# A change to a kernel

A Trainium2 kernel in raw Bass. Each change is traced through the code before it is run; then its result is given, and at the end why.

## The inputs

From the reference program:

~~~python
D_MODEL = 1024
BATCH = 1
SEQ = 2048
DEPTH = 1
HEAD_DIM = 64
ATTN_GROUPS = ((128, 1), (512, 4), (2048, 16))
N_ATTN_GROUPS = len(ATTN_GROUPS)
HEADS_PER_GROUP = 8
N_ATTN_HEADS = N_ATTN_GROUPS * HEADS_PER_GROUP
ATTN_OUT_WIDTH = HEADS_PER_GROUP * HEAD_DIM
QKV_WIDTH = 3 * N_ATTN_HEADS * HEAD_DIM
BLOCK = 128
REL_BUCKETS = 32
REL_MAX_DIST = 2048
SSM_WIDTH = D_MODEL // 2
SSM_GROUP = 16
SSM_GROUPS = SSM_WIDTH // SSM_GROUP
SSM_STATE = 64
IN_WIDTH = QKV_WIDTH + SSM_WIDTH + 2 * D_MODEL
N_EXPERTS = 32
TOP_K = 4
D_FF = D_MODEL
SWIGLU_LIMIT = 7.0
SWIGLU_ALPHA = 1.702
EPS = 1e-6
kernel_name = "hybrid_dilated_attn_s5_moe_block"
~~~

The reference program's inputs, by name, type and shape:

~~~text
x: float32 [1, 2048, 1024]
g_mix: float32 [1, 1024]
w_in: float32 [1, 1024, 7168]
q_gain: float32 [1, 3, 64]
k_gain: float32 [1, 3, 64]
rel_bias: float32 [32, 24]
ssm_a_re: float32 [1, 32, 64]
ssm_a_im: float32 [1, 32, 64]
ssm_log_dt: float32 [1, 32]
ssm_b_re: float32 [1, 32, 64, 16]
ssm_b_im: float32 [1, 32, 64, 16]
ssm_c_re: float32 [1, 32, 16, 64]
ssm_c_im: float32 [1, 32, 16, 64]
ssm_d: float32 [1, 512]
w_glu: float32 [1, 512, 512]
b_glu: float32 [1, 512]
w_attn_proj: float32 [1, 512, 1024]
w_ssm_proj: float32 [1, 512, 1024]
w_out: float32 [1, 1024, 1024]
g_ffn: float32 [1, 1024]
w_router: float32 [1, 1024, 32]
b_router: float32 [1, 32]
w_gate_up: float32 [1, 32, 1024, 2048]
b_gate_up: float32 [1, 32, 2048]
w_down: float32 [1, 32, 1024, 1024]
b_down: float32 [1, 32, 1024]
~~~

## The kernel

This version passes the check below. Parts that the changes do not touch are left out, as marked.

~~~python
from contextlib import ExitStack
import numpy as np
import concourse.bass as bass
from concourse import mybir
ALU = mybir.AluOpType
ACT = mybir.ActivationFunctionType
AX = mybir.AxisListType
F32 = mybir.dt.float32
F32R = mybir.dt.float32r
I32 = mybir.dt.int32
U32 = mybir.dt.uint32
ds = bass.ds
# ... lines 13 to 15 left out
S = 2048
NT = S // P
# ... lines 18 to 24 left out
CH = 512
NCH = S // CH
NBLK = CH // P
# ... lines 28 to 97 left out
def project(nc, x, g_row, w_in, ident, ssm, rel_bias, onehot, prm, tab_d, rows_d, rep_d, u_d, qkv_d, gate_d):
# ... lines 99 to 117 left out
    with ExitStack() as ctx:
# ... lines 119 to 158 left out
        before = [sum(k == Q for k in kinds[:n]) for n in range(len(kinds) + 1)]
# ... lines 160 to 164 left out
        with nc.Block() as block:
# ... lines 166 to 169 left out
            def _(sp):
# ... lines 171 to 180 left out
                def store(n):
# ... lines 182 to 184 left out
                    if kind == GATE:
                        f, c = divmod(t, NCH)
# ... lines 187 to 251 left out
            def _(pe):
                def turn(b):
                    pe.wait_ge(h_ready, b + 1)
                    for h in range(2):
                        if b:
                            pe.wait_ge(hl_ready, 2 * (b - 1) + h + 1)
                        for k in range(4):
                            last = pe.transpose(pt[h][:, k * P:(k + 1) * P],
                                                xt[b % XR][:, (4 * h + k) * P:(4 * h + k + 1) * P], ident[:, :])
                        last.then_inc(turned, 1)
                turn(0)
                for m, (kind, _, _) in enumerate(mats):
                    for t in range(NT):
                        n = m * NT + t
                        if m == 0 and t + 1 < NT:
                            turn(t + 1)
# ... lines 268 to 271 left out
                        for k in range(KD):
# ... lines 273 to 275 left out
                            if kind == GATE:
                                f, c = divmod(t, NCH)
# ... lines 278 to 1049 left out
                            turn_q(n + 1)
                        elif j == 2:
                            turn_k(n + 1)
                    if 0 <= step - 2 < NU:
                        turn_p(step - 2)
                    if 0 <= step - 3:
                        values(step - 3)
            @block.scalar
            def _(act):
                act.wait_ge(zeros, 2)
                def save_q(n):
                    act.wait_ge(q_turned, n + 1)
                    for e in range(2):
                        rows = slice(DH * e, DH * e + DH)
                        act.activation(qz[n % 2][rows, e:HG:2, :], qk[rows, :, :], ACT.Copy).then_inc(q_ready, 1)
                def probabilities(u):
                    n, j = divmod(u, PB)
                    off = first(n)
                    for e in range(2):
                        h = 2 * j + e
                        act.wait_ge(s_read, 2 * u + e + 1)
                        if e == 0 and u >= 3:
                            act.wait_ge(t_mm, u - 2)
                        act.activation(pp[u % 3][:, e, off:], sc[u % 3][:, e, off:], ACT.Exp, bias=ao[n % AO][:, h, DH:DH + 1],
                                       scale=-1.0, accum_out=ao[n % AO][:, h, DH + 1:DH + 2]).then_inc(p_ready, 1)
                def save_o(n):
                    act.wait_ge(pv_mm, PB * (n + 1))
                    act.activation(ao[n % AO][:, :, 0:DH], ob[n % 2][:, :].rearrange("p (h d) -> p h d", h=HG),
                                   ACT.Copy).then_inc(o_saved, 1)
                save_q(0)
                for u in range(NU):
                    n, j = divmod(u, PB)
                    probabilities(u)
                    if j == 0 and n + 1 < NBL:
                        save_q(n + 1)
                    if j == 3 and n:
                        save_o(n - 1)
                save_o(NBL - 1)
            @block.vector
            def _(dve):
                dve.wait_ge(gain_in, 64)
                dve.scalar_tensor_tensor(gains[1][:, :], gains[0][:, :], -(DH ** -0.5), gains[1][:, :], ALU.mult,
                                         ALU.mult).then_inc(gain_ready, 1)
                dve.wait_ge(gain_ready, 1)
                def save_k(n):
                    g = blocks[n][0]
                    dve.wait_ge(k_turned, n + 1)
                    dve.tensor_scalar(kT[n % 2][:, :, P:2 * P], qk[:, :, :], gains[1][:, g:g + 1], None,
                                      ALU.mult).then_inc(k_ready, 1)
                def add_bias(u):
                    n, j = divmod(u, PB)
                    off = first(n)
                    if j == 0 and blocks[n][0] != blocks[n - 1][0]:
                        dve.wait_ge(bias_in[blocks[n][0]], 16)
                    if j == 0 and n >= AO:
                        dve.wait_ge(ao_out[n % AO], 16 * (n // AO))
                    dve.wait_ge(s_mm, u + 1)
                    if u >= 3:
                        dve.wait_ge(p_ready, 2 * (u - 3) + 2)
                    for e in range(2):
                        h = 2 * j + e
                        dve.tensor_tensor_reduce(sc[u % 3][:, e, off:], sb[u % 3][:, e, off:],
                                                 bias[:, HG * blocks[n][0] + h, off:], 1.0, MASKED, ALU.add, ALU.min,
                                                 ao[n % AO][:, h, DH:DH + 1]).then_inc(s_read, 1)
                def save_p(u):
                    off = first(u // PB)
                    dve.wait_ge(t_mm, u + 1)
                    if u >= 3:
                        dve.wait_ge(pv_mm, u - 2)
                    dve.tensor_copy(ppT[u % 3][:, :, off:], tb[u % 2][:, :, off:]).then_inc(pt_ready, 1)
                save_k(0)
                for step in range(NU + 2):
                    n, j = divmod(step, PB)
                    if step < NU:
                        add_bias(step)
                    if j == 2 and n + 1 < NBL:
                        save_k(n + 1)
                    if step >= 2:
                        save_p(step - 2)
def mix(nc, ident, yT_d, att_d, gate_d, weights, b_glu, w_out, spare, mixed_d):
# ... lines 1130 to 1135 stand in the diff
        ring = [t_.sb(f"ring{r}", [P, 2, CH]) for r in range(GR)]
        gh, gl, wsh, wsl, wah, wal = weights
        bg = t_.sb("bg", [P, KA])
        a_at, c_at, m_at = KA * CH, KA * CH + 2 * NG * HG * RW, KA * CH + 2 * NG * HG * RW + 2 * AW
        y = spare[:, 0:a_at].rearrange("p (k n) -> p k n", k=KA)
        yh, yl, ah, al = ([t_.sb(f"{n}{z}", [P, KA, CH], F32R) for z in range(2)] for n in ("yh", "yl", "ah", "al"))
        sg = [t_.sb(f"sg{z}", [P, CH]) for z in range(2)]
        mx = [t_.sb(f"mx{r}", [P, CH]) for r in range(MR)]
        tb = [t_.sb(f"tb{z}", [P, CH]) for z in range(2)]
        a = [[spare[:, a_at + n * HG * RW:a_at + (n + 1) * HG * RW].rearrange("p (h w) -> p h w", h=HG)
              for n in range(z * NG, (z + 1) * NG)] for z in range(2)]
        low, den, rden = ([t_.sb(f"{n}{z}", [P, HG]) for z in range(2)] for n in ("low", "den", "rden"))
        dif, wgt, part = ([t_.sb(f"{n}{z}", [P, NG, HG]) for z in range(2)] for n in ("dif", "wgt", "part"))
        comb, (m1, m2) = ([spare[:, at + n * AW:at + (n + 1) * AW] for n in range(2)] for at in (c_at, m_at))
        pg = [t_.ps(f"g{z}") for z in range(2)]
        pt = [t_.ps(f"t{z}", (P, NFT, P)) for z in range(2)]
        po = [t_.ps(f"o{z}") for z in range(OB)]
        ring_in = [t_.sem(f"ring_in{r}") for r in range(GR)]
        a_in = [t_.sem(f"a_in{z}") for z in range(2)]
        mx_out = [t_.sem(f"mx_out{r}") for r in range(MR)]
        (bg_in, y_in, yh_ready, yl_ready, glu_mm, sig, gated, y2h_ready, y2l_ready, step, added,
         dif_ready, w_ready, combined, turned, ah_ready, al_ready, mm, weighed_a, weighed_b, mx_ready, wo_in) = t_.sems(
            "bg_in y_in yh_ready yl_ready glu_mm sig gated y2h_ready y2l_ready step added "
            "dif_ready w_ready combined turned ah_ready al_ready mm weighed_a weighed_b mx_ready wo_in")
        def flat(t):
            return t[:, :, :].rearrange("p k n -> p (k n)")
        with nc.Block() as block:
            @block.sync
            def _(sp):
                def load_gates(t):
                    c, o = divmod(t, NO)
                    r = t % GR
                    if t >= GR:
                        sp.wait_ge(weighed_a, t - GR + 1)
                        sp.wait_ge(weighed_b, t - GR + 1)
                    sp.dma_start(ring[r][:, :, :], gate_d[:, o:2 * NO:NO, c * CH:(c + 1) * CH]).then_inc(ring_in[r], 16)
                def load_y(c):
                    if c:
                        sp.wait_ge(y2l_ready, c)
                    sp.dma_start(y[:, :, :], yT_d[:, :, c * CH:(c + 1) * CH]).then_inc(y_in, 16)
                def load_att(n):
                    if n >= 2:
                        sp.wait_ge(combined, n - 1)
                    for g in range(NG):
                        sp.dma_start(a[n % 2][g][:, :, :].rearrange("p h w -> p (h w)"),
                                     att_d[g, n * P:(n + 1) * P, :]).then_inc(a_in[n % 2], 16)
                def store(t):
                    c, o = divmod(t, NO)
                    sp.wait_ge(mx_ready, t + 1)
                    sp.dma_start(mixed_d[:, o, c * CH:(c + 1) * CH], mx[t % MR][:, :]).then_inc(mx_out[t % MR], 16)
                load_y(0)
                load_att(0)
                load_att(1)
                sp.dma_start(bg[:, :], b_glu).then_inc(bg_in, 16)
                for n in range(2, NBLK + 2):
                    load_att(n)
                for t in range(GR):
                    load_gates(t)
                for c in range(NCH):
                    for o in range(NO):
                        t = c * NO + o
                        if o == 0 and c + 1 < NCH:
                            load_y(c + 1)
                        if t + GR < NCH * NO:
                            load_gates(t + GR)
                        if c == NCH - 1 and o < 4:
                            if o == 0:
                                sp.wait_ge(y2l_ready, NCH)
# ... lines 1204 to 1211 stand in the diff
                    sp.wait_ge(mx_out[r], 16 * len(range(r, NCH * NO, MR)))
            @block.tensor
            def _(pe):
                def turn(n):
                    pe.wait_ge(combined, n + 1)
                    if n >= 2:
                        pe.wait_ge(al_ready, n - 1)
                    for f in range(NFT):
                        last = pe.transpose(pt[n % 2][:, f, :], comb[n % 2][:, f * P:(f + 1) * P], ident[:, :])
                    last.then_inc(turned, 1)
                def glu(c, parts=range(KA)):
                    z = c % 2
                    pe.wait_ge(yl_ready, c + 1)
                    for f in parts:
                        if KA * c + f >= 2:
                            pe.wait_ge(sig, KA * c + f - 1)
                        for k in range(KA):
                            for w, x in ((gh, yh), (gh, yl), (gl, yh)):
                                last = pe.matmul(pg[f % 2][:, :], w[:, k, f * P:(f + 1) * P], x[z][:, k, :],
                                                 start=(k == 0 and w is gh and x is yh), stop=(k == KA - 1 and w is gl))
                        last.then_inc(glu_mm, 1)
                def product(c, o, j):
                    z, t = c % 2, c * NO + o
                    b = (2 * t + j) % OB
                    if t >= 2:
                        pe.wait_ge((weighed_b, weighed_a)[j], t - 1)
                    if o == 0:
                        pe.wait_ge(*((y2l_ready, c + 1), (al_ready, NBLK * c + NBLK))[j])
                    wh, wl, xh, xl = ((wsh, wsl, yh, yl), (wah, wal, ah, al))[j]
                    for k in range(KA):
                        for w, x in ((wh, xh), (wh, xl), (wl, xh)):
                            last = pe.matmul(po[b][:, :], w[:, k, o * P:(o + 1) * P], x[z][:, k, :],
                                             start=(k == 0 and w is wh and x is xh), stop=(k == KA - 1 and w is wl))
                    last.then_inc(mm, 1)
                glu(0, range(KA // 2))
                turn(0)
                glu(0, range(KA // 2, KA))
                turn(1)
                product(0, 0, 0)
                product(0, 1, 0)
                turn(2)
                turn(3)
                for c in range(NCH):
                    more = c + 1 < NCH
# ... lines 1256 to 1265 stand in the diff
                def split_y(c):
                    act.wait_ge(y_in, 16 * c + 16)
                    if c >= 2:
                        act.wait_ge(mm, 2 * NO * (c - 1))
                    act.activation(flat(yh[c % 2]), flat(y), ACT.Copy).then_inc(yh_ready, 1)
                def sigmoid(c, f):
                    act.wait_ge(glu_mm, KA * c + f + 1)
                    if KA * c + f >= 2:
                        act.wait_ge(gated, KA * c + f - 1)
                    act.activation(sg[f % 2][:, :], pg[f % 2][:, :], ACT.Sigmoid, bias=bg[:, f:f + 1]).then_inc(sig, 1)
                def split_gated(c):
                    act.wait_ge(gated, KA * c + KA)
                    act.activation(flat(yh[c % 2]), flat(y), ACT.Copy).then_inc(y2h_ready, 1)
                def weigh(n):
                    act.wait_ge(dif_ready, n + 1)
                    if n >= 2:
                        act.wait_ge(combined, n - 1)
                    act.activation(wgt[n % 2][:, :, :], dif[n % 2][:, :, :], ACT.Exp).then_inc(w_ready, 1)
                def save(n):
                    act.wait_ge(turned, n + 1)
                    act.activation(ah[n // NBLK % 2][:, :, n % NBLK * P:(n % NBLK + 1) * P], pt[n % 2][:, :, :],
                                   ACT.Copy).then_inc(ah_ready, 1)
                split_y(0)
                weigh(0)
                weigh(1)
                act.wait_ge(bg_in, 16)
                sigmoid(0, 0)
                sigmoid(0, 1)
                save(0)
                sigmoid(0, 2)
                sigmoid(0, 3)
                split_gated(0)
                save(1)
                weigh(2)
                weigh(3)
# ... lines 1301 to 1316 stand in the diff
                def split_y(c):
                    dve.wait_ge(yh_ready, c + 1)
                    tt(flat(yl[c % 2]), flat(y), flat(yh[c % 2]).bitcast(F32), ALU.subtract).then_inc(yl_ready, 1)
                def gate(c, f):
                    dve.wait_ge(sig, KA * c + f + 1)
                    tt(y[:, f, :], y[:, f, :], sg[f % 2][:, :], ALU.mult).then_inc(gated, 1)
                def split_gated(c):
                    dve.wait_ge(y2h_ready, c + 1)
                    tt(flat(yl[c % 2]), flat(y), flat(yh[c % 2]).bitcast(F32), ALU.subtract).then_inc(y2l_ready, 1)
                chain = Steps(dve, step)
                def compare(n):
                    z = n % 2
                    dve.wait_ge(a_in[z], 16 * NG * (n // 2) + 16 * NG)
                    m = [x[:, :, DH] for x in a[z]]
                    chain(tt(low[z][:, :], m[0], m[1], ALU.min))
                    chain(tt(low[z][:, :], low[z][:, :], m[2], ALU.min))
                    for g in range(NG):
                        last = tt(dif[z][:, g, :], low[z][:, :], m[g], ALU.subtract)
                    last.then_inc(dif_ready, 1)
                def combine(n):
                    z = n % 2
                    dve.wait_ge(w_ready, n + 1)
                    for g in range(NG):
                        last = tt(part[z][:, g, :], wgt[z][:, g, :], a[z][g][:, :, DH + 1], ALU.mult)
                    chain(last)
                    chain(tt(den[z][:, :], part[z][:, 0, :], part[z][:, 1, :], ALU.add))
                    chain(tt(den[z][:, :], den[z][:, :], part[z][:, 2, :], ALU.add))
                    chain(dve.reciprocal(rden[z][:, :], den[z][:, :]))
                    chain(tt(part[z][:, :, :], wgt[z][:, :, :], rden[z][:, :].unsqueeze(1).to_broadcast([P, NG, HG]),
                             ALU.mult))
                    def weighted(dst, g):
                        return tt(dst[:, :].rearrange("p (h d) -> p h d", h=HG), a[z][g][:, :, 0:DH],
                                  part[z][:, g, :].unsqueeze(2).to_broadcast([P, HG, DH]), ALU.mult)
                    weighted(m1, 0)
                    weighted(m2, 1)
                    if n >= 2:
                        dve.wait_ge(turned, n - 1)
                    chain(weighted(comb[z], 2))
                    tt(m1[:, :], m1[:, :], m2[:, :], ALU.add).then_inc(added, 1)
                    dve.wait_ge(added, n + 1)
                    tt(comb[z][:, :], comb[z][:, :], m1[:, :], ALU.add).then_inc(combined, 1)
                def save(n):
                    part_ = (slice(None), slice(None), slice(n % NBLK * P, (n % NBLK + 1) * P))
                    z = n // NBLK % 2
                    dve.wait_ge(ah_ready, n + 1)
                    tt(al[z][part_], pt[n % 2][:, :, :], ah[z][part_].bitcast(F32), ALU.subtract).then_inc(al_ready, 1)
                def weighed(t):
                    r = t % GR
                    dve.wait_ge(ring_in[r], 16 * (t // GR) + 16)
                    dve.wait_ge(mm, 2 * t + 1)
                    if t >= 2:
                        dve.wait_ge(mx_ready, t - 1)
                    tt(tb[t % 2][:, :], po[2 * t % OB][:, :], ring[r][:, 1, :], ALU.mult).then_inc(weighed_b, 1)
                    dve.wait_ge(mm, 2 * t + 2 if t else 3)
                    if t >= MR:
                        dve.wait_ge(mx_out[t % MR], 16 * (t // MR))
                    tt(mx[t % MR][:, :], po[(2 * t + 1) % OB][:, :], ring[r][:, 0, :], ALU.mult).then_inc(weighed_a, 1)
                split_y(0)
                compare(0)
                compare(1)
                combine(0)
                gate(0, 0)
                gate(0, 1)
                combine(1)
                gate(0, 2)
                gate(0, 3)
                save(0)
                split_gated(0)
                save(1)
                compare(2)
                compare(3)
                combine(2)
                combine(3)
                save(2)
                save(3)
# ... lines 1392 to 1409 stand in the diff
                for t in range(NCH * NO):
                    pool.wait_ge(weighed_b, t + 1)
                    pool.wait_ge(weighed_a, t + 1)
                    pool.tensor_tensor(mx[t % MR][:, :], mx[t % MR][:, :], tb[t % 2][:, :], ALU.add).then_inc(mx_ready, 1)
def route(nc, x, mixed_d, w, g_row, w_router, b_router, empty_slots, ident, upper, ones, acc_d, h2_d, slots_d,
          table_d):
    with ExitStack() as ctx:
        t_ = Tools(nc, ctx, "rt")
        wh, wl = (t_.sb(n, [P, KD, D], F32R) for n in ("wh", "wl"))
        mh, ml = ([t_.sb(f"{n}{z}", [P, D], F32R) for z in range(2)] for n in ("mh", "ml"))
        gb = t_.sb("gb", [P, D])
        wr = t_.sb("wr", [P, KD, NE])
        br = t_.sb("br", [1, NE])
        xt, mt, x1, h2 = ([t_.sb(f"{n}{z}", [P, D]) for z in range(2)] for n in ("x", "m", "x1", "h2"))
        h2T = t_.sb("h2T", [P, KD, P])
        zero = t_.sb("zero", [P, D])
        junk = t_.sb("junk", [P, D])
        ss, ms, rms, rstd, top, nbest, esum, resum, tok = (t_.sb(n, [P, 1]) for n in (
            "ss", "ms", "rms", "rstd", "top", "nbest", "esum", "resum", "tok"))
        lg, mask, chosen = (t_.sb(n, [P, NE]) for n in ("lg", "mask", "chosen"))
        v8 = t_.sb("v8", [P, 8])
        i8 = t_.sb("i8", [P, 8], U32)
        idx, ex, rsel, slot = (t_.sb(n, [P, TOPK]) for n in ("idx", "ex", "rsel", "slot"))
        ecol = t_.sb("ecol", [P, NE])
        hot, rk = (t_.sb(n, [P, TOPK, NE]) for n in ("hot", "rk"))
        slot_i = [t_.sb(f"slot_i{z}", [P, TOPK], U32) for z in range(2)]
        pay = [t_.sb(f"pay{z}", [P, TOPK, 2], I32) for z in range(2)]
        cnt, two = (t_.sb(n, [P, NE]) for n in ("cnt", "two"))
        both, upto, before = (t_.sb(n, [P, 3 * NE]) for n in ("both", "upto", "before"))
        row, ei, nth, second, tail, later, last_ = (t_.sb(n, [P, 1]) for n in (
            "row", "ei", "nth", "second", "tail", "later", "last"))
        tab = t_.sb("tab", [P, TW])
        tab_i = t_.sb("tab_i", [P, TW], I32)
        po = [[t_.ps(f"o{z}{h}") for h in range(2)] for z in range(2)]
        pt = [t_.ps(f"t{h}") for h in range(2)]
        pl, pr = t_.ps("l"), t_.ps("r")
        x_in = [t_.sem(f"x_in{z}") for z in range(2)]
        x1_out = [t_.sem(f"x1_out{z}") for z in range(2)]
        h2_out = [t_.sem(f"h2_out{z}") for z in range(2)]
        tick = t_.sem("tick")
        (wh_ready, wl_ready, mh_ready, ml_ready, c_in, pre, pad_out, iot, mm, x1_ready, step, ms_ready, rms_ready, h2_ready, turned, h2T_ready, lg_mm, ex_in,
         ex_ready, mask_ready, rank_mm, rank_read, pay_ready, pay_free, sc_out, cnt_mm, fin, tab_out) = t_.sems(
            "wh_ready wl_ready mh_ready ml_ready c_in pre pad_out iot mm x1_ready step ms_ready rms_ready h2_ready turned h2T_ready lg_mm ex_in "
            "ex_ready mask_ready rank_mm rank_read pay_ready pay_free sc_out cnt_mm fin tab_out")
        rows = lambda ap, t: ap[ds(t * P, P), :]
        with nc.Block() as block:
            @block.sync
            def _(sp):
                sp.dma_start(gb[:, :], on_rows(g_row, P)).then_inc(c_in, 16)
                sp.dma_start(wr[:, :, :], w_router).then_inc(c_in, 16)
                sp.dma_start(br[:, :], on_rows(b_router, 1)).then_inc(c_in, 16)
                sp.dma_start(slots_d, empty_slots).then_inc(pre, 16)
                with sp.Fori(0, NT // 2) as i:
                    for z in range(2):
                        t = 2 * i + z
                        sp.wait_ge(h2_ready, t + 1)
                        sp.dma_start(xt[z][:, :], rows(x, t)).then_inc(x_in[z], 16)
                        sp.dma_start(mt[z][:, :].rearrange("p (k n) -> p k n", k=KD),
                                     mixed_d[:, :, ds(t * P, P)]).then_inc(x_in[z], 16)
            @block.scalar
            def _(act):
                act.sem_inc(h2T_ready, 2)
                for z in range(2):
                    act.sem_inc(x1_out[z], 16)
                    act.sem_inc(h2_out[z], 16)
                act.wait_ge(pad_out, 1)
                for g in range(NGT):
                    act.dma_start(h2_d[S + g * P:S + (g + 1) * P, :], zero[:, :]).then_inc(pre, 16)
                    act.dma_start(acc_d[S + g * P:S + (g + 1) * P, :], zero[:, :]).then_inc(pre, 16)
                def normalise(t, z):
                    act.wait_ge(ms_ready, t + 1)
                    act.activation(rms[:, :], ms[:, :], ACT.Sqrt).then_inc(rms_ready, 1)
                    act.dma_start(rows(acc_d, t), x1[z][:, :]).then_inc(x1_out[z], 16)
                    act.wait_ge(h2_ready, t + 3)
                    act.dma_start(rows(h2_d, t), h2[z][:, :]).then_inc(h2_out[z], 16)
                def save(t):
                    for h in range(2):
                        act.wait_ge(turned, 2 * t + h + 3)
                        if h == 0:
                            act.wait_ge(lg_mm, t + 1)
                        act.activation(h2T[:, 4 * h:4 * h + 4, :], pt[h][:, :].rearrange("p (k n) -> p k n", k=4),
                                       ACT.Copy).then_inc(h2T_ready, 1)
# ... lines 1492 to 1500 left out
                def tile(i, z, more):
# ... lines 1502 to 1504 left out
                    save(t + 1)
                    if more:
# ... lines 1507 to 1512 left out
                save(0)
# ... lines 1514 to 1528 left out
            def _(pe):
# ... lines 1530 to 1543 left out
                def turn(t, z):
                    pe.wait_ge(h2_ready, t + 3)
                    for h in range(2):
                        if h == 0:
                            pe.wait_ge(h2T_ready, 2 * t + 2)
                        for k in range(4):
                            last = pe.transpose(pt[h][:, k * P:(k + 1) * P],
                                                h2[z][:, (4 * h + k) * P:(4 * h + k + 1) * P], ident[:, :])
                        last.then_inc(turned, 1)
# ... lines 1553 to 1565 left out
                turn(0, 0)
                project(1, 1, 1)
                logits(0)
                with pe.Fori(0, NT // 2 - 1) as i:
                    for z in range(2):
                        t = 2 * i + z
                        project(t + 2, z, 0)
                        turn(t + 1, 1 - z)
# ... lines 1574 to 1576 left out
                turn(NT - 1, 1)
# ... lines 1578 to 1604 left out
            def _(dve):
# ... lines 1606 to 1632 left out
                def choose(t, z, chain, more=False):
# ... lines 1634 to 1651 left out
                    if more:
# ... lines 1653 to 1661 left out
                def tile(i, z, more):
# ... lines 1663 to 1665 left out
                    choose(t, z, chain, more)
# ... lines 1667 to 1724 left out
def experts(nc, ident, w_gu, b_gu, w_down, b_down, h2_d, acc_d, slots_d, table_d):
# ... lines 1726 to 1728 left out
    with ExitStack() as ctx:
# ... lines 1730 to 1763 left out
        with nc.Block() as block:
# ... lines 1765 to 1845 left out
            def _(pe):
                pe.sem_inc(down_mm, 1)
                n0, n1, n = numbers(pe)
                def turn(i, b, nb):
                    g, h = divmod(b, 2)
                    if b >= 2:
                        pe.wait_ge(xl_ready, B6 * i + b - 1)
                    for k in range(4):
                        last = pe.transpose(gu[b % 2][:, k * P:(k + 1) * P],
                                            xg[:, g, (4 * h + k) * P:(4 * h + k + 1) * P], ident[:, :])
                    last.then_inc(turned, counts_for(b, nb))
# ... lines 1857 to 1883 left out
                def tile(i, size):
# ... lines 1885 to 1892 left out
                    for g in range(ng):
                        turn(i + 1, 2 * g, 2 * ng)
                        turn(i + 1, 2 * g + 1, 2 * ng)
                        down_product(i, NF - 1, g, ng)
                pe.wait_ge(g_in, 16 * G3)
                for b in range(B6):
                    turn(0, b, B6)
# ... lines 1900 to 2098 left out
~~~

## The check

Each version is built for the chip and then run in the instruction-level simulator with its race detector on. The run must end, and the outputs must be finite and agree with the reference within bounds. A version can fail by a data race, a semaphore race, a deadlock, NaN or inf, wrong values, a read of memory that it has not written, or a refusal by the build. The simulator fills memory that was never written with NaN and refuses most reads of bytes that still belong to an earlier tile.

## Change 1, to the kernel above

~~~diff
--- before.py
+++ after.py
@@ -1130,6 +1130,7 @@
     KA = AW // P
     NO = D // P
     NG = len(GROUPS)
+    COMBINE_AT, TURN_AT, GLU_AT = (0, 2, 4, 6), (1, 3, 5, 7), 4
     GR, MR, OB = 3, 3, 4
     with ExitStack() as ctx:
         t_ = Tools(nc, ctx, "mix")
@@ -1204,8 +1205,8 @@
                                 sp.wait_ge(turned, NT)
                             sp.dma_start(spare[:, 2 * o * D:2 * (o + 1) * D],
                                          w_out[:, 2 * o:2 * (o + 1), :].rearrange("p k n -> p (k n)")).then_inc(wo_in, 16)
-                        if c + 1 < NCH and o < NBLK and NBLK * (c + 1) + o + 2 < NT:
-                            load_att(NBLK * (c + 1) + o + 2)
+                        if c + 1 < NCH and o in TURN_AT and NBLK * (c + 1) + TURN_AT.index(o) + 2 < NT:
+                            load_att(NBLK * (c + 1) + TURN_AT.index(o) + 2)
                         store(t)
                 sp.wait_ge(wo_in, 64)
                 for r in range(MR):
@@ -1256,10 +1257,10 @@
                     for o in range(NO):
                         if c or o >= 2:
                             product(c, o, 0)
-                        if more and 1 <= o < 1 + NBLK:
-                            turn(NBLK * (c + 1) + o - 1)
+                        if more and o in TURN_AT:
+                            turn(NBLK * (c + 1) + TURN_AT.index(o))
                         product(c, o, 1)
-                        if more and o == NBLK:
+                        if more and o == GLU_AT:
                             glu(c + 1)
             @block.scalar
             def _(act):
@@ -1301,16 +1302,19 @@
                 save(2)
                 save(3)
                 for c in range(NCH - 1):
-                    weigh(NBLK * (c + 1))
-                    for j in range(NBLK):
-                        if j + 1 < NBLK:
-                            weigh(NBLK * (c + 1) + j + 1)
-                        save(NBLK * (c + 1) + j)
-                        if j == 1:
-                            split_y(c + 1)
+                    n = NBLK * (c + 1)
+                    weigh(n)
+                    split_y(c + 1)
+                    save(n)
+                    weigh(n + 1)
+                    save(n + 1)
+                    weigh(n + 2)
                     for f in range(KA):
                         sigmoid(c + 1, f)
                     split_gated(c + 1)
+                    save(n + 2)
+                    weigh(n + 3)
+                    save(n + 3)
             @block.vector
             def _(dve):
                 tt = dve.tensor_tensor
@@ -1392,18 +1396,19 @@
                 for c in range(NCH):
                     more = c + 1 < NCH
                     for o in range(NO):
-                        if more and o == 3:
+                        if more and o == 1:
                             split_y(c + 1)
-                        if more and o < NBLK:
-                            compare(NBLK * (c + 1) + o)
-                            combine(NBLK * (c + 1) + o)
+                        if more and o in COMBINE_AT:
+                            n = NBLK * (c + 1) + COMBINE_AT.index(o)
+                            compare(n)
+                            combine(n)
                         weighed(c * NO + o)
-                        if more and 1 <= o < 1 + NBLK:
-                            save(NBLK * (c + 1) + o - 1)
-                        if more and o == NBLK + 1:
+                        if more and o == GLU_AT + 1:
                             for f in range(KA):
                                 gate(c + 1, f)
                             split_gated(c + 1)
+                        if more and o in TURN_AT:
+                            save(NBLK * (c + 1) + TURN_AT.index(o))
             @block.gpsimd
             def _(pool):
                 t_.clear_used(pool)
~~~

### Trace

1. The diff, in order.
   - Constants: `COMBINE_AT` is (0,2,4,6), `TURN_AT` is (1,3,5,7), `GLU_AT` is 4.
   - SP: `load_att` moves to o in `TURN_AT` (buffers `a[n%2]`, semaphores `combined` and `a_in`).
   - PE: `turn` moves to o = 1,3,5,7 (banks `pt`, buffers `comb`); `glu(c+1)` stays after o = 4.
   - ACT: `split_y` comes right after the first `weigh`; the last two saves and the last weigh follow `split_gated`.
   - DVE: `split_y` moves to o = 1, compare/combine to even o, saves to odd o; the gates stay at o = 5 and now precede that o's save.

   No tile, bank or semaphore is added. Here NCH = NBLK = KA = 4, NO = 8, NT = 16, and n = 4(c+1).

2. SP indices. `load_att(n+2)` to `load_att(n+5)` issue at o = 1,3,5,7, each before `store(t)`.
   - c = 0 (n = 4) issues 6,7,8,9, after the preamble's 0 to 5.
   - c = 1 issues 10 to 13.
   - c = 2 issues 14 and 15; 16 and 17 are cut by `< NT`.

   Every block is loaded once and in order. `sp.wait_ge(combined, n - 1)` for block 6 needs combined 5, from combine(4) at DVE o = 0. Block 7 needs 6 from o = 2, block 8 needs 7 from o = 4, and block 9 needs 8 from o = 6. All come earlier than the SP trip that waits.

3. Does a compare want a block whose load SP can only issue later? At o = 1, SP first runs `load_gates(8c+4)`, which waits for weighed 8c+2, that is weighed(c,1).
   - compare(n+2), at DVE o = 4, comes after weighed(c,1).
   - compare(n+3), at o = 6, needs SP o = 3 and so weighed(c,3), which is also earlier.
   - compare(n) and compare(n+1) use blocks issued at o = 5 and 7 of the previous chunk, or in the preamble for c = 0.

   The `a_in[z]` threshold 48(n//2)+48 stays unambiguous: the next load of that parity waits for `combined`, after the previous compare took its full count.

4. Can DVE `split_y(c+1)` at o = 1 stall for good? It waits yh_ready c+2.
   - ACT gives that after `weigh(n)`, whose dif_ready n+1 comes from compare(n) at DVE o = 0.
   - ACT `split_y` also waits `y_in` 16(c+2). `load_y(c+1)` is the first item of SP's o = 0, ahead of `load_gates`. It needs y2l_ready c+1, reached in the previous chunk's o = 5 or the preamble.
   - For c ≥ 1 ACT also waits mm 16c. All chunk c-1 products are done by weighed(c-1,7), which precedes compare(n).

   No dependency points forward.

5. Is the earlier `split_y` a data hazard? It writes `yh[(c+1)%2]` and then `yl[(c+1)%2]`. Their last readers are the products of chunk c-1, and mm 16c counts exactly those 16c products. The yl write follows through yh_ready. For c = 0 the z = 1 halves are new. `y` is reloaded only after `sp.wait_ge(y2l_ready, c)`, which follows both readers of the old contents. The earlier position is covered.

6. First half of a trip, c = 0, n = 4.
   - DVE o = 0: compare(4), combine(4) (w_ready 5 from weigh(4)), weighed(0).
   - PE: product(0,0,1), whose al_ready 4 comes from the preamble; then turn(4) with combined 5 and al_ready 3; then product(0,1,1).
   - mm counts are 3 after (0,0,1) and 4 after (0,1,1), as `2 * t + 2 if t else 3` expects.
   - DVE o = 1: split_y(1), weighed(1), save(4), which needs ACT save(4) and so turned 5.
   - ACT then runs weigh(5), with dif_ready 6 from DVE o = 2, and save(5), with turned 6 from PE o = 3. PE's turn(5) needs combined 6 (o = 2) and al_ready 4.
   - ACT weigh(6) needs compare(6) at DVE o = 4.

   All of this advances.

7. The knot at o = 4 and 5: do sigmoids, gates, `glu` and turn(n+2) wait in a ring? After product(c,4,1), PE runs `glu(c+1)`.
   - Its f = 2 and f = 3 need only sigmoids 0 and 1, and those need gates of the previous chunk only. So `glu` finishes before any new gate.
   - PE then runs product(c,5,0), which needs weighed(c,3), and turn(n+2), which needs combined n+3 from DVE o = 4. That combine uses weigh(n+2), which ACT issues before the sigmoids.
   - product(c,5,1) releases weighed(c,5), and DVE starts the gates. Gate 0 frees sigmoid 2, gate 1 frees sigmoid 3.
   - ACT `split_gated` takes gated 4(c+1)+4, and DVE `split_gated` takes y2h_ready.

   There is no ring here. Had weigh(n+2) stood behind the sigmoids, there would be one.

8. After the gates: ACT save(n+2) needs turned n+3, already issued at PE o = 5. DVE save(n+2) follows `split_gated` and takes ah_ready n+3. DVE o = 6 runs compare(n+3) and combine(n+3); weigh(n+3) is ACT's next item. PE o = 7 runs product(c,7,0), which needs weighed(c,5), then turn(n+3) with combined n+4 and al_ready n+2 (save(n+1), o = 3). weighed(c,7) and save(n+3) follow. The next chunk's product(c+1,0,1) waits al_ready 4(c+1)+4, which save(n+3) reaches with no later dependency.

9. PSUM banks. `pt[n%2]` is rewritten by turn(n) only at al_ready n-1, after ACT's and DVE's reads of block n-2; DVE's read waits ah_ready, so those two never overlap. A `po` bank is reused after weighed(t-2). `pg[f%2]` waits on `sig`. The Trainium skill says any two engines in one bank and quadrant at once raise a collision; each pair is serialised.

10. Remaining reuse.
    - `ah`/`al[(c+1)%2]` were read by chunk c-1; turn(n) sits behind those products on PE, and the skill states that matmuls complete in program order, so `turned` covers them.
    - `comb[z]` is protected by turned n-1: combine(n+2) at o = 4 needs turn(n) from o = 1.
    - `dif[z]` is rewritten after combine(n-2) waited w_ready; `wgt[z]` waits combined n-1.
    - ACT `split_gated` overwrites yh only after all sigmoids, hence after all `glu` reads.

    Same-engine chains inside combine keep their own waits, and the new neighbours share no buffer.

11. Tail: at c = 3, `w_out` overwrites `spare` after y2l_ready 4 and turned 16. turn(15) is now at c = 2, o = 7, still earlier. It covers `y`, `a`, `comb`, `m1` and `m2`, since combined 16 precedes that turn. No later `load_att` exists.

12. Weighing: counts stay monotone, with one incrementing engine per compute semaphore and no changed operand. The riskiest new access is the early `split_y` write to `yh[(c+1)%2]`, closed by `act.wait_ge(mm, 2 * NO * (c - 1))`; the riskiest ordering is step 7, closed by weigh(n+2) preceding the sigmoids. The forecast is a pass.

Verdict before the run: it passes the check (chance of passing: 92 in 100).

### Result

The version passed the check. It also gave the right result on a Trainium2 chip.

## Why change 1 passed

A near version deadlocked:

~~~text
DeadlockException: Deadlock detected!
simulate(): machine quiescent with 17 timeline(s) still parked — deadlock:
  core 0 I-17296: parked on SemWait { wait: SyncWait { sync_type: semaphore, id: 237, ant_name: Some("mix_combined"), wait_mode: sem_ge_imm, wait_value: Some(6), wait_reg: None }, receive_overhead_ns: 0 }
  core 0 I-17660: parked on SemWait { wait: SyncWait { sync_type: semaphore, id: 237, ant_name: Some("mix_combined"), wait_mode: sem_ge_imm, wait_value: Some(6), wait_reg: None }, receive_overhead_ns: 12 }
[cut]
~~~

From that version to this one:

~~~diff
--- before.py
+++ after.py
@@ -1206,6 +1206,6 @@
                             sp.dma_start(spare[:, 2 * o * D:2 * (o + 1) * D],
                                          w_out[:, 2 * o:2 * (o + 1), :].rearrange("p k n -> p (k n)")).then_inc(wo_in, 16)
-                        if c + 1 < NCH and o < NBLK and NBLK * (c + 1) + o + 2 < NT:
-                            load_att(NBLK * (c + 1) + o + 2)
+                        if c + 1 < NCH and o in TURN_AT and NBLK * (c + 1) + TURN_AT.index(o) + 2 < NT:
+                            load_att(NBLK * (c + 1) + TURN_AT.index(o) + 2)
                         store(t)
                 sp.wait_ge(wo_in, 64)
@@ -1306,8 +1306,8 @@
                     weigh(n)
                     split_y(c + 1)
+                    save(n)
                     weigh(n + 1)
-                    save(n)
+                    save(n + 1)
                     weigh(n + 2)
-                    save(n + 1)
                     for f in range(KA):
                         sigmoid(c + 1, f)
@@ -1404,10 +1404,10 @@
                             combine(n)
                         weighed(c * NO + o)
-                        if more and o in TURN_AT:
-                            save(NBLK * (c + 1) + TURN_AT.index(o))
                         if more and o == GLU_AT + 1:
                             for f in range(KA):
                                 gate(c + 1, f)
                             split_gated(c + 1)
+                        if more and o in TURN_AT:
+                            save(NBLK * (c + 1) + TURN_AT.index(o))
             @block.gpsimd
             def _(pool):
~~~

The place that could most easily break is the handshake between Scalar and Vector saves. For c = 0, n = 4: Vector's `save(4)` at o = 1 executes `dve.wait_ge(ah_ready, n + 1)`, so Scalar's `save(n)` must come before `weigh(n + 1)`, whose dif_ready 6 comes from `compare(5)` at Vector's o = 2. The passing order `save(n)`, `weigh(n + 1)` gives that.

The near version had `weigh(n + 1)` first. Scalar then waits for compare(5), which is queued behind Vector's `save(4)`, and that waits for Scalar's `save(4)`, queued behind `weigh(5)`. So `combined` stops at 5. The message shows two waits on mix_combined for 6; likely they are PE's `turn(5)` and SP's `load_att(7)`, since the message does not name them.

Two more rings stood behind that one, not run: `weigh(n + 2)` ahead of `save(n + 1)`, and Vector's save(n + 2) ahead of the gates at o = 5, while Scalar's save(n + 2) follows sigmoids 2 and 3, which need those gates. The passing version puts Vector's save after `split_gated(c + 1)`.

The rule comes from the code: on each in-order queue, a wait must not need work queued behind something that waits for this queue's later items. The Trainium skill's PSUM page states strict FIFO for ScalarE and VectorE.

The trace in hindsight. Steps 6 and 8 decided it: step 6 has Scalar's save(4) precede weigh(5), and step 8 has Vector's save(n+2) follow `split_gated`. Step 12 names step 7's weigh(n+2) as the riskiest ordering; the near run stopped earlier, at the order of save(n) and weigh(n + 1).

Step 5 is false in "mm 16c counts exactly those 16c products": chunk c-1 has 16 products, and 16c counts every product of chunks 0 to c-1 (32 for c = 2, of which chunk 1 has 16). The protection it claims still holds.

The pass settles the doubt about a ring in steps 4, 6, 7 and 8. Step 7's ring, with weigh(n+2) behind the sigmoids, is not run. Some steps rest on left-out lines: step 1's numbers on `P`, `D` and `AW`, step 9 on how `t_.ps` places banks, and step 10 on the waits of `Steps`.

To carry over. When weigh, save and gate steps are re-spread over two in-order engine queues, follow each wait to the item that satisfies it and check that no item ahead of that one waits for something later on the first queue.
